# A change to a kernel

A Trainium2 kernel in raw Bass. Each change is traced through the code before it is run; then its result is given, and at the end why.

## The inputs

From the reference program:

~~~python
D_MODEL = 1024
BATCH = 1
SEQ = 256
DEPTH = 2
N_MIXERS = 2
N_RWKV_LAYERS = (DEPTH + 1) // 2
N_DSA_LAYERS = DEPTH // 2
N_META = 16
D_FF = 2816
NORM_EPS = 1e-6
HEAD_DIM = 64
ROPE_DIM = HEAD_DIM // 4
ROPE_THETA = 500000.0
RWKV_HEADS = D_MODEL // HEAD_DIM
D_DECAY_LORA = 64
D_AAA_LORA = 64
D_GATE_LORA = 160
RWKV_LN_EPS = 64e-5
ATT_HEADS = D_MODEL // HEAD_DIM
ATT_KV_HEADS = 4
ATT_GROUP = ATT_HEADS // ATT_KV_HEADS
IDX_HEADS = 8
IDX_DIM = 64
TOPK_MAX = 256
Q_BLOCK = 128
ATT_Q_W = ATT_HEADS * HEAD_DIM
ATT_KV_W = ATT_KV_HEADS * HEAD_DIM
IDX_Q_W = IDX_HEADS * IDX_DIM
ATT_SPLITS = (ATT_Q_W, ATT_Q_W + ATT_KV_W, ATT_Q_W + 2 * ATT_KV_W,
              ATT_Q_W + 2 * ATT_KV_W + IDX_Q_W, ATT_Q_W + 2 * ATT_KV_W + IDX_Q_W + IDX_DIM)
ATT_IN_W = ATT_Q_W + 2 * ATT_KV_W + IDX_Q_W + IDX_DIM + IDX_HEADS
DEPTH_2 = 1
RET_HEADS = 4
RET_DV = D_MODEL // RET_HEADS
RET_DK = RET_DV // 2
RET_CHUNK = 128
SC_WIDTH = D_MODEL
CONV_WIDTH = 3
NSA_DH = 64
WINDOW = 512
def setup_inputs(seed=0):
    out = dict(first_inputs(seed))
    for name, value in second_inputs(seed + 1).items():
        if name != "x":
            out[name + "_2"] = value
    return out
def setup_inputs(seed=0):
    import zlib
    import numpy as np
    out = dict(_drawn_inputs(seed))
    spreads = {}
    factors = {'rk_w1': 2.879,
     'rk_w2': 3.019,
     'rk_k_k': 2.696,
     'at_q_g': 8.0,
     'at_k_g': 8.0,
     'attn_norm_w_2': 3.171,
     'ret_norm_w_2': 39.097,
     'nsa_cmp_pos_2': 200.0,
     'ffn_norm_w_2': 15.925,
     'final_norm_w_2': 20.354,
     'nsa_cmp_w1_2': 3.472,
     'nsa_cmp_w2_2': 3.124}
    for name, (base, spread) in spreads.items():
        noise = np.random.default_rng([zlib.crc32(name.encode()), seed]).standard_normal(out[name].shape)
        drawn = base * np.exp(spread * noise) if base else spread * noise
        out[name] = __import__('jax').numpy.asarray(drawn.astype(out[name].dtype))
    for name, factor in factors.items():
        out[name] = (out[name] * factor).astype(out[name].dtype)
    return out
~~~

## The kernel

This version passes the check below. Parts that the changes do not touch are left out, as marked.

~~~python
from contextlib import ExitStack
import numpy as np
import concourse.bass as bass
from concourse import mybir
ALU = mybir.AluOpType
ACT = mybir.ActivationFunctionType
F32 = mybir.dt.float32
F32R = mybir.dt.float32r
AX_X = mybir.AxisListType.X
P = 128
D = 1024
DT = D // P
SEQ = 256
N_META = 16
T = SEQ + N_META
CHUNKS = [(0, N_META), (N_META, P), (N_META + P, P)]
HD = 64
FF = 2816
FT = FF // P
N_CMP = 15
RING = 6
PER = 16
# ... lines 23 to 25 left out
LEVELS = 7
NEG = -1e30
STAGES = [
# ... lines 29 to 42 left out
def stage_starts():
    starts, at = [], 0
    for name, kt, nt in STAGES:
        if name in ("ffn", "ffn2"):
            at = -(-at // PER) * PER
        starts.append(at)
        at += kt * nt
    return starts, -(-at // PER)
STARTS, N_SLOTS = stage_starts()
PARAMS = {}
def _param(name, columns):
    PARAMS[name] = (sum(c for _, c in PARAMS.values()), columns)
for _n, _c in (("norm", 48), ("mix", 48), ("w0", 8), ("a0", 8), ("k_k", 8), ("k_a", 8), ("r_k", 8),
               ("lnx_g", 8), ("lnx_b", 8), ("q_g", 1), ("k_g", 1), ("norm2", 8), ("ret_norm", 8),
               ("sc_conv", 24), ("cmp_pos", 32), ("ffn_norm2", 8), ("ffn_conv", 132), ("final", 8)):
    _param(_n, _c)
N_PARAM = sum(c for _, c in PARAMS.values())
CONSTS = {}
# ... lines 61 to 67 stand in the diff
N_CONST = sum(int(np.prod(s)) for _, s in CONSTS.values())
EPS_RMS, EPS_LNX, EPS_RET = range(3)
def constants():
    c = {n: np.zeros((P,) + s, np.float32) for n, (_, s) in CONSTS.items()}
    r = np.arange(P)
    c["ident"][:] = np.eye(P)
# ... lines 74 to 77 left out
            for d in range(half):
                c[name][base + d + half, base + d] = -1
                c[name][base + d, base + half + d] = 1
    for n in range(LEVELS):
# ... lines 82 to 87 stand in the diff
    for t0, _ in CHUNKS:
        c["reset"][:, t0] = 0
    inv = (np.float32(500000.0) ** (-np.arange(0, 16, 2, dtype=np.float32) / 16)).astype(np.float32)
    ang = (np.arange(T, dtype=np.float32)[:, None] * inv).astype(np.float32)
    d = r % HD
    c["cos"][:] = np.where(d[:, None] < 16, np.cos(ang).T[d % 8], 1)
    c["sin"][:] = np.where(d[:, None] < 16, np.sin(ang).T[d % 8], 0)
    theta = (np.float32(10000.0) ** (-np.linspace(0, 1, 64, dtype=np.float32))).astype(np.float32)
    ang = (np.arange(SEQ, dtype=np.float32)[:, None] * theta).astype(np.float32)
    c["ret_cos"][:] = np.cos(ang).T[r % 64]
    c["ret_sin"][:] = np.sin(ang).T[r % 64]
    for n, (t0, size) in enumerate(CHUNKS):
# ... lines 100 to 113 left out
def build(nc, stream, x_in, params, consts, decay, out):
    with ExitStack() as ctx:
# ... lines 116 to 119 left out
        S = Semaphores()
        place = [-(-nc.sbuf_base // 32) * 32]
        def at_next(name, shape, dtype=F32):
            t = nc.alloc_sbuf_tensor_at(name, shape, dtype, offset=place[0])
            place[0] += -(-int(np.prod(shape[1:])) * 4 // 32) * 32
            return t
        X = at_next("X", [P, DT, T])
        wring = at_next("wring", [P, RING, PER * P])
        par = at_next("par", [P, N_PARAM])
        con = at_next("con", [P, N_CONST])
        rms = at_next("rms", [P, 2, T])
        small = at_next("small", [P, 704])
        shared = place[0]
        H = at_next("H", [P, DT, T])
        T0 = at_next("T0", [P, DT, T])
# ... lines 135 to 141 stand in the diff
        in_high = at_next("in_high", [P, DT, T], F32R)
        in_low = at_next("in_low", [P, DT, T], F32R)
        hid_high = at_next("hid_high", [P, FT, T], F32R)
        hid_low = at_next("hid_low", [P, FT, T], F32R)
        normed = at_next("normed", [P, DT, T])
        silu_out = at_next("silu_out", [P, 2, T])
        hidden = at_next("hidden", [P, 2, T])
        conv_in = at_next("conv_in", [P, 2, 2, T])
        conv_out = at_next("conv_out", [P, 2, 2, T])
        ps = ctx.enter_context(nc.psum_tensor("ps", [P, 8, 512], F32))
        def const(name):
            at, shape = CONSTS[name]
            v = con[:, at:at + int(np.prod(shape))]
            return v.rearrange("p (a b) -> p a b", a=shape[0]) if len(shape) == 2 else v
        def param(name, n=0):
            at = PARAMS[name][0] + 8 * n
            return par[:, at:at + 8]
        def column(name, n=0):
            at = PARAMS[name][0] + n
            return par[:, at:at + 1]
        def eps(n):
            at = CONSTS["eps"][0] + n
            return con[:, at:at + 1]
        def carve(owner, *shapes):
            at, views = 0, []
            for shape in shapes:
                n = int(np.prod(shape))
                v = owner[:, at:at + n]
                if len(shape) == 2:
                    v = v.rearrange("p (a b) -> p a b", a=shape[0])
                if len(shape) == 3:
                    v = v.rearrange("p (a b c) -> p a b c", a=shape[0], b=shape[1])
                if len(shape) == 4:
                    v = v.rearrange("p (a b c d) -> p a b c d", a=shape[0], b=shape[1], c=shape[2])
                views.append(v)
                at += n
            assert at <= owner.shape[1], at
# ... lines 179 to 187 stand in the diff
            group, (2, T), (2, T), (6, HD), (2, 4, T), (3, 4, P), (4, 256), (2, 12), (2, 4), (2, 4), (2, 4),
            (16, 4 * N_CMP))
        (ns_gate, ns_cmp_hid, ns_cmp_k, ns_cmp_v, ns_kc, ns_vc, ds_wi, ds_top) = carve(
# ... lines 191 to 193 left out
        ret_decay = T1[:, :, :].rearrange("p a t -> p (a t)")[:, 0:2048]
        DSA_STEPS = [(c, c, t0, C, 0, at_kg[:, 0, 0:t0 + C], T1[:, c, 0:t0 + C],
                      [(k0, KC, at_vg[0:KC, kc, :]) for kc, (k0, KC) in enumerate(CHUNKS[:c + 1])], True, True)
                     for c, (t0, C) in enumerate(CHUNKS)]
        NSA_STEPS = []
        for c in range(2):
            t0, keys = N_META + c * P, (c + 1) * P
            NSA_STEPS.append((3 * c, c, t0, P, 0, ns_kc[:, :], const("neg_cmp")[:, c, :],
                              [(0, N_CMP, ns_vc[0:N_CMP, :])], True, False))
            for b in range(2):
                NSA_STEPS.append((3 * c + 1 + b, c, t0, P, 1 + b, at_kg[:, b, N_META:N_META + keys],
                                  const("neg")[:, 1 + c, N_META:N_META + keys],
# ... lines 206 to 211 stand in the diff
        for name, kt, nt in STAGES:
            tiles_before.append(len(owners))
            act_before.append(n_act)
# ... lines 215 to 226 left out
        def slot_of_ffn(n):
            return any(0 <= n - STARTS[i] // PER < FFN_SLOTS for i, st in enumerate(STAGES) if st[0] in ("ffn", "ffn2"))
        FFN_STAGES = [i for i, st in enumerate(STAGES) if st[0] in ("ffn", "ffn2")]
        FFN_NORMS = (0, 2, 3, 5, 7)
        def stage_number(name, nth=0):
            return [i for i, s in enumerate(STAGES) if s[0] == name][nth]
# ... lines 233 to 236 left out
        def _(sp):
            sp.dma_start(con[:, :], consts).then_inc(S["consts_loaded"], 16)
            sp.dma_start(par[:, :], params).then_inc(S["consts_loaded"], 16)
# ... lines 240 to 272 left out
        def _(pe):
# ... lines 274 to 319 left out
            def linear(name, rhs, nth=0, size=T, before_k=None):
                s = stage_number(name, nth)
                _, kt, nt = STAGES[s]
# ... lines 323 to 326 left out
            def feed_forward(f, size=T, tokens=slice(0, T)):
# ... lines 328 to 333 left out
                def pair(turn, p):
                    for half in range(2):
                        if conv:
                            value, step, name = a + 2 * (p - 2) + half + 1, 2 * RING, "act_emptied"
                        elif half == 0:
                            value, step, name = a + p - 1, RING, "act_emptied"
                        else:
                            value, step, name = d + p - 1, RING, "dve_emptied"
                        pe.wait_ge(S[name], value if turn is None else turn * step + value)
# ... lines 343 to 376 left out
            def per_tile(weights, source, banks, size, done):
                for i, bank in enumerate(banks):
                    mm = pe.matmul(ps[:, bank, 0:size], weights, source(i), start=True, stop=True)
                mm.then_inc(S[done], 1)
# ... lines 381 to 464 stand in the diff
                    if n == 0:
                        pe.wait_ge(S[pre + "_staged"], g + 1)
                    else:
                        pe.wait_ge(S[pre + "_biased"], g * count + n)
                    settle(C)
# ... lines 470 to 474 left out
                def values(n, c, t0, C, _, keys, bias, parts, first, last):
                    pe.wait_ge(S[pre + "_probs"], g * count + (n + 1))
                    settle(C)
                    for kc, (k0, KC, _) in enumerate(parts):
                        for h in range(4):
                            mm = pe.transpose(ps[0:KC, 4 + kc, h * P:h * P + C], at_p[0:C, n % 2, h, k0:k0 + KC],
                                              ident[0:C, 0:C])
                    mm.then_inc(S[pre + "_turned_probs"], 1)
                    pe.wait_ge(S[pre + "_probs_copied"], g * count + (n + 1))
                    if first:
                        pe.wait_ge(S[pre + "_o_copied"], g * chunks + (c + 1))
                    settle(C)
                    for h in range(4):
                        p, u = HD * (h % 2), h // 2
                        for kc, (k0, KC, v) in enumerate(parts):
# ... lines 490 to 501 left out
            full = slice(0, T)
# ... lines 503 to 506 left out
            for i, (name, buf) in enumerate((("rk_r", T0), ("rk_k", T2), ("rk_v", T0))):
# ... lines 508 to 510 left out
            linear("rk_w1", lambda k: T2[:, k, :])
# ... lines 512 to 518 left out
            linear("rk_g1", lambda k: T2[:, k, :])
            pe.wait_ge(S["act_emptied"], owners[tiles_done("rk_g1") - 1][1])
            linear("rk_g2", lambda k: rk_lora[:, 2 + k, :])
            pe.wait_ge(S["rk_kk_squared"], 1)
            pe.wait_ge(S["act_emptied"], owners[tiles_done("rk_g2") - 1][1])
            per_tile(head_ones, lambda i: T1[:, i, :], range(8), T, "rk_kk_summed")
            pe.wait_ge(S["rk_bonus_in"], 1)
# ... lines 526 to 533 stand in the diff
            pe.wait_ge(S["rk_y_squared"], 1)
            per_tile(head_ones, lambda i: T1[:, i, :], range(8), T, "rk_y_var")
            pe.wait_ge(S["rk_out_ready"], 1)
            linear("rk_o", lambda k: T0[:, k, :])
# ... lines 538 to 555 left out
            for c, (t0, C) in enumerate(CHUNKS):
                for j in range(2):
                    pe.transpose(ps[0:C, c, j * P:(j + 1) * P], A[:, 12 + j, t0:t0 + C], ident)
                mm = pe.transpose(ps[0:C, c, 2 * P:3 * P], A[:, 19, t0:t0 + C], ident)
            mm.then_inc(S["ds_turned"], 1)
            pe.wait_ge(S["ds_turned_copied"], 1)
            for n, (t0, C) in enumerate(CHUNKS[1:]):
# ... lines 563 to 660 left out
        def _(act):
            def copy(o, i, scale=1.0):
                return act.activation(o, i, ACT.Copy, scale=scale)
# ... lines 664 to 691 left out
            def feed_forward(f, size=T, tokens=slice(0, T)):
# ... lines 693 to 696 left out
                for k in range(DT):
                    act.wait_ge(S["normed_ready"], DT * f + k + 1)
                    copy(in_high[:, k, tokens], normed[:, k, tokens]).then_inc(S["in_high_ready"], 1)
                high_parts(f, 1)
                def pair(turn, p):
                    after = lambda value, step: value if turn is None else turn * step + value
                    if conv:
                        act.wait_ge(S["conved"], after(2 * p + 2, 2 * RING))
                        for half in range(2):
                            act.wait_ge(S["linear_ready"], after(base + 2 * p + half + 1, 2 * RING))
                            copy(conv_in[:, p % 2, half, TB], ps[:, (base + 2 * p + half) % 4, 0:SEQ]
# ... lines 708 to 722 left out
                    pair(None, p)
                with act.Fori(0, FT // RING) as turn:
                    for p in range(alone, alone + RING):
# ... lines 726 to 749 stand in the diff
                chunks = steps[-1][1] + 1
                def exponentials(n, c, t0, C, _, keys, *rest):
                    act.wait_ge(S[pre + "_max"], g * count + (n + 1))
                    for h in range(4):
                        row = at_p[0:C, n % 2, h, 0:keys.shape[1]]
                        ins = act.activation(row, row, ACT.Exp, bias=at_max[0:C, n % 2, h:h + 1],
                                             accum_out=at_sum[0:C, n % 2, h:h + 1])
                    ins.then_inc(S[pre + "_exp"], 1)
                def copies(n, c, t0, C, _, keys, bias, parts, first, last):
                    act.wait_ge(S[pre + "_turned_probs"], g * count + (n + 1))
                    for kc, (k0, KC, _) in enumerate(parts):
                        ins = copy(at_pt[0:KC, kc, :, 0:C],
                                   ps[0:KC, 4 + kc, :].rearrange("p (a t) -> p a t", a=4)[:, :, 0:C])
                    ins.then_inc(S[pre + "_probs_copied"], 1)
                    if last:
                        act.wait_ge(S[pre + "_o_ready"], g * chunks + (c + 1))
# ... lines 766 to 771 left out
            full = slice(0, T)
# ... lines 773 to 786 left out
            act.activation(T1[:, :, :], T1[:, :, :], ACT.Sqrt).then_inc(S["rk_kk_rooted"], 1)
            act.wait_ge(S["rk_logs_ready"], 1)
            act.activation(T1[:, :, :], T1[:, :, :], ACT.Exp).then_inc(S["rk_exps_ready"], 1)
            act.activation(A[:, 24:32, :], T2[:, :, :], ACT.Exp).then_inc(S["rk_exps_ready"], 1)
            act.drain()
            act.activation(T2[:, :, :], T2[:, :, :], ACT.Exp, scale=-1.0).then_inc(S["rk_exps_ready"], 1)
# ... lines 793 to 800 stand in the diff
            norm(2, T, full)
            feed_forward(1)
            norm(3, T, full)
# ... lines 804 to 806 left out
            for n, (first, count) in enumerate(((20, 8), (28, 4))):
                act.wait_ge(S["ds_summed"], n + 1)
                act.activation(A[:, first:first + count, :], ps[:, 0:count, 0:T], ACT.Sqrt, bias=eps(EPS_RMS),
                               scale=1.0 / HD).then_inc(S["ds_rooted"], 1)
            act.wait_ge(S["ds_turned"], 1)
            for c, (t0, C) in enumerate(CHUNKS):
                ins = copy(at_vtm[0:C, c, :], ps[0:C, c, 0:256])
                if c:
                    ins = copy(ds_wi[:, c - 1, :], ps[:, c, 256:264], scale=8 ** -0.5 * HD ** -0.5)
            ins.then_inc(S["ds_turned_copied"], 1)
# ... lines 817 to 822 left out
            def put_ds(g, t0, C):
                return copy(T2[:, bass.ds(g * 2, 2), t0:t0 + C],
# ... lines 825 to 833 left out
            copy(ret_vt.rearrange("p c j v -> p (c j v)"), ps[:, 0:4, :].rearrange("p a b -> p (a b)")
                 ).then_inc(S["ret_v_copied"], 1)
            act.wait_ge(S["ret_o_ready"], 1)
            copy(A[:, 40:48, TB], ps[:, :, 0:SEQ]).then_inc(S["ret_o_copied"], 1)
# ... lines 838 to 849 left out
            for c in range(2):
                copy(at_vtm[:, 2 * c:2 * c + 2, :], ps[:, 4 + c, :].rearrange("p (a v) -> p a v", a=2))
                ins = copy(ns_gate[:, c, :], ps[:, 6, c * P:c * P + 48])
            ins.then_inc(S["ns_turned_copied"], 1)
# ... lines 854 to 872 left out
        def _(pool):
# ... lines 874 to 890 left out
        def _(dve):
            def tt(o, a, b, op):
                return dve.tensor_tensor(o, a, b, op)
# ... lines 894 to 897 left out
            def tokens_of(v, n):
                return v.unsqueeze(1).to_broadcast([v.shape[0], n, v.shape[1]])
# ... lines 900 to 933 left out
            def conv_feed_forward(s):
                a = act_before[s]
                at = PARAMS["ffn_conv"][0]
# ... lines 937 to 964 left out
            def rk_prepare():
# ... lines 966 to 970 left out
                for i, m in enumerate((0, 2, 3, 1, 4, 5)):
                    if i >= 2:
                        dve.wait_ge(S["linear_ready"], tiles_done(names[i - 2]))
                    for k in range(DT):
                        stt((T0, T2)[i % 2][:, k, :], T1[:, k, :], param("mix", m)[:, k:k + 1], H[:, k, :],
                            ALU.mult, ALU.add).then_inc(S["rk_mixed"], 1)
# ... lines 977 to 980 left out
                tt(T1[:, :, :], T0[:, :, :], T0[:, :, :], ALU.mult).then_inc(S["rk_kk_squared"], 1)
                tt(T2[:, :, :], R, tiles_of(param("r_k"), DT, T), ALU.mult)
                dve.wait_ge(S["rk_kk_summed"], 1)
                dve.tensor_scalar(T1[:, :, :], ps[:, :, 0:T], 1e-24, None, ALU.max).then_inc(S["rk_kk_clamped"], 1)
# ... lines 985 to 988 left out
                dve.reciprocal(T1[:, :, :], T1[:, :, :])
                dve.drain()
                tt(T0[:, :, :], T0[:, :, :], T1[:, :, :], ALU.mult)
                dve.drain()
                tt(B, B, T0[:, :, :], ALU.mult)
                tt(T1[:, :, :], T2[:, :, :], K, ALU.mult).then_inc(S["rk_bonus_in"], 1)
                dve.tensor_scalar(W, W, -float(np.exp(-0.5)), None, ALU.mult)
                dve.drain()
                for k in range(DT):
                    dve.tensor_tensor_scan(T2[:, k, :], const("reset"), A[:, 24 + k, :], 0.0, ALU.mult, ALU.add)
# ... lines 999 to 1001 left out
                for c, (t0, C) in enumerate(CHUNKS):
                    dve.tensor_copy(rk_mid[:, c, :], T2[:, :, t0 + C // 2])
                dve.drain()
                for c, (t0, C) in enumerate(CHUNKS):
                    tt(T2[:, :, t0:t0 + C], T2[:, :, t0:t0 + C], tiles_of(rk_mid[:, c, :], DT, C), ALU.subtract)
                dve.drain()
                tt(T1[:, :, :], T2[:, :, :], W, ALU.subtract)
# ... lines 1009 to 1011 left out
                stt(T0[:, :, :], T0[:, :, :], -1.0, T1[:, :, :], ALU.mult, ALU.mult)
                dve.wait_ge(S["rk_exps_ready"], 2)
                tt(R, R, W, ALU.mult)
                for c, (t0, C) in enumerate(CHUNKS):
                    dve.tensor_copy(rk_end[:, c, :], A[:, 24:32, t0 + C - 1])
                dve.wait_ge(S["rk_exps_ready"], 3)
                tt(B, B, T2[:, :, :], ALU.mult)
                tt(K, K, T2[:, :, :], ALU.mult)
                dve.wait_ge(S["rk_exps_ready"], 4)
                dve.drain()
# ... lines 1022 to 1059 stand in the diff
                for i, src in enumerate((T0[:, bass.ds(g * 2, 2), :], A[:, bass.ds(g * 2, 2), :])):
                    dve.tensor_copy(rk_ar[:, :, i, :], src)
                for i, first in enumerate((32, 8, 16)):
                    dve.tensor_copy(rk_bkv[:, i, :, :], A[:, bass.ds(g * 2 + first, 2), :])
                dve.tensor_copy(rk_sc[:, :, :], rk_end[:, 0:2, bass.ds(g * 2, 2)])
                dve.drain()
                dve.sem_inc(S["rk_staged"], 1)
            def rk_finish():
                Y = A[:, 24:32, :]
                dve.wait_ge(S["rk_y_summed"], 1)
                stt(Y, ps[:, :, 0:T], -1.0 / HD, Y, ALU.mult, ALU.add)
                dve.drain()
                tt(T1[:, :, :], Y, Y, ALU.mult).then_inc(S["rk_y_squared"], 1)
                dve.wait_ge(S["rk_y_rooted"], 1)
                dve.reciprocal(T1[:, :, :], T1[:, :, :])
                dve.drain()
                tt(Y, Y, T1[:, :, :], ALU.mult)
                dve.drain()
                for k in range(DT):
                    dve.tensor_scalar(A[:, 24 + k, :], A[:, 24 + k, :], param("lnx_g")[:, k:k + 1],
                                      param("lnx_b")[:, k:k + 1], ALU.mult, ALU.add)
                dve.drain()
                tt(Y, Y, H[:, :, :], ALU.add)
                dve.drain()
                tt(T0[:, :, :], Y, A[:, 40:48, :], ALU.mult).then_inc(S["rk_out_ready"], 1)
            def rope(first, count, swapped):
                tt(T0[:, 0:count, :], ps[:, 0:count, 0:T], tokens_of(const("sin"), count), ALU.mult)
                x = A[:, first:first + count, :]
                tt(x, x, tokens_of(const("cos"), count), ALU.mult)
                dve.drain()
                tt(x, x, T0[:, 0:count, :], ALU.add).then_inc(S[swapped], 1)
            def attend(g, pre, steps, gates):
# ... lines 1092 to 1099 left out
                def weighted(n, c, t0, C, branch, keys, *rest):
# ... lines 1101 to 1108 left out
                    tt(p, p, inv.unsqueeze(2).to_broadcast([C, 4, nk]), ALU.mult).then_inc(S[pre + "_probs"], 1)
# ... lines 1110 to 1114 left out
            def ds_select(n):
                c = n + 1
                score, a, b = T2[:, 0, :], T2[:, 1, :], T2[:, 2, :]
                dve.wait_ge(S["ds_relu"], n + 1)
                dve.tensor_scalar(score, T0[:, 0, :], ds_wi[:, n, 0:1], None, ALU.mult)
                for h in range(1, 8):
                    dve.drain()
                    ins = stt(score, T0[:, h, :], ds_wi[:, n, h:h + 1], score, ALU.mult, ALU.add)
                ins.then_inc(S["ds_scored"], 1)
                dve.drain()
                tt(score, score, const("causal")[:, c, :], ALU.mult)
                dve.drain()
                tt(a, score, const("neg")[:, c, :], ALU.add)
                for _ in range(8):
# ... lines 1129 to 1134 left out
                stt(b, a, -2e38, const("causal")[:, c, :], ALU.is_lt, ALU.mult)
                dve.drain()
                dve.tensor_scalar(T1[:, c, :], b, -NEG, NEG, ALU.mult, ALU.add).then_inc(S["ds_selected"], 1)
            full = slice(0, T)
            dve.wait_ge(S["consts_loaded"], 32)
            norm(0, T, full, param("norm", 0))
            feed_forward(0)
            residual("ffn_out", 0, factor=0.5)
            norm(1, T, full, param("norm", 1))
# ... lines 1144 to 1151 stand in the diff
            feed_forward(stage_number("ffn", 1))
            residual("ffn_out", 1, factor=0.5)
            norm(3, T, full, param("norm", 3))
            feed_forward(stage_number("ffn", 2))
# ... lines 1156 to 1165 left out
            for n, (first, count) in enumerate(((0, 8), (8, 4), (14, 5))):
# ... lines 1167 to 1169 left out
            dve.tensor_copy(T1[:, 0, :], const("neg")[:, 0, :])
# ... lines 1171 to 1191 left out
            tt(A[:, 0:8, TB], A[:, 0:8, TB], T0[:, :, TB], ALU.add).then_inc(S["ret_roped"], 1)
# ... lines 1193 to 1210 left out
            for k in range(DT):
                ins = stt(T0[:, k, TB], A[:, 40 + k, TB], param("ret_norm")[:, k:k + 1], A[:, 16 + k, TB],
                          ALU.mult, ALU.mult)
            ins.then_inc(S["ret_y_ready"], 1)
            dve.wait_ge(S["act_emptied"], owners[tiles_done("ret_mg") - 1][1])
            tt(T2[:, :, TB], A[:, 0:8, TB], A[:, 8:16, TB], ALU.mult).then_inc(S["merged"], 1)
# ... lines 1217 to 1233 left out
            tt(T2[:, :, TB], T2[:, :, TB], A[:, 24:32, TB], ALU.add).then_inc(S["merged"], 1)
            dve.wait_ge(S["act_emptied"], owners[tiles_done("nsa_in") - 1][1])
            for kv in range(2):
                if kv:
                    dve.wait_ge(S["linear_ready"], tiles_done("cmp_k1"))
                for half in range(2):
                    p = slice(HD * half, HD * half + HD)
                    for m0 in range(2):
                        for g in range(4):
                            src = A[p, 8 + 4 * kv + g, TB].rearrange("p (c l) -> p l c", l=16)
                            o = ns_blk[p, 8 * m0:8 * m0 + 8, g * N_CMP:(g + 1) * N_CMP]
                            at = PARAMS["cmp_pos"][0] + 16 * kv + 8 * m0
                            pos = par[p, at:at + 8].unsqueeze(2).to_broadcast([HD, 8, N_CMP])
                            ins = tt(o, src[:, half::2, m0:m0 + N_CMP], pos, ALU.add)
                ins.then_inc(S["ns_blocks"], 1)
            dve.wait_ge(S["ns_turned_copied"], 1)
            for c in range(2):
                at = CONSTS["any_cmp"][0] + c
# ... lines 1252 to 1270 left out
            tt(T2[:, :, TB], T2[:, :, TB], A[:, 0:8, TB], ALU.add).then_inc(S["merged"], 1)
# ... lines 1272 to 1276 left out
def weight_stream(inp):
# ... lines 1278 to 1291 left out
    at = inp["at_w_in"][0]
# ... lines 1293 to 1333 left out
    for name, (_, n) in PARAMS.items():
# ... lines 1335 to 1355 left out
~~~

## The check

Each version is built for the chip and then run in the instruction-level simulator with its race detector on. The run must end, and the outputs must be finite and agree with the reference within bounds. A version can fail by a data race, a semaphore race, a deadlock, NaN or inf, wrong values, a read of memory that it has not written, or a refusal by the build. The simulator fills memory that was never written with NaN and refuses most reads of bytes that still belong to an earlier tile.

## Change 1, to the kernel above

~~~diff
--- before.py
+++ after.py
@@ -61,7 +61,7 @@
 def _const(name, *shape):
     CONSTS[name] = (sum(int(np.prod(s)) for _, s in CONSTS.values()), shape)
 for _n, _s in (("ident", (P,)), ("ones", (P,)), ("head_ones", (P,)), ("rope_swap", (P,)), ("ret_swap", (P,)),
-               ("level", (LEVELS, P)), ("tri", (2, P)), ("reset", (T,)), ("cos", (T,)), ("sin", (T,)),
+               ("level", (LEVELS, P)), ("level_0t", (P,)), ("tri", (2, P)), ("reset", (T,)), ("cos", (T,)), ("sin", (T,)),
                ("ret_cos", (SEQ,)), ("ret_sin", (SEQ,)), ("causal", (3, T)), ("neg", (3, T)),
                ("neg_cmp", (2, N_CMP)), ("any_cmp", (2,)), ("eps", (3,))):
     _const(_n, *_s)
@@ -82,6 +82,7 @@
         m = 1 << n
         t, s = r[:, None], r[None, :]
         c["level"][:, n] = (t // (2 * m) == s // (2 * m)) & (t // m % 2 == 1) & (s // m % 2 == 0)
+    c["level_0t"][:] = c["level"][:, 0].T
     c["tri"][:, 0] = r[:, None] < r[None, :]
     c["tri"][:, 1] = r[:, None] <= r[None, :]
     c["reset"][:] = 1
@@ -135,7 +136,7 @@
         T1 = at_next("T1", [P, DT, T])
         T2 = at_next("T2", [P, DT, T])
         A = at_next("A", [P, 48, T])
-        group = at_next("group", [P, 7744])
+        group = at_next("group", [P, 9664])
         place[0] = shared
         w_high = at_next("w_high", [P, SPLIT_RING, HALF * P], F32R)
         w_low = at_next("w_low", [P, SPLIT_RING, HALF * P], F32R)
@@ -179,9 +180,15 @@
             return views
         ident, ones, head_ones = const("ident"), const("ones"), const("head_ones")
         rope_swap, ret_swap, level, tri = const("rope_swap"), const("ret_swap"), const("level"), const("tri")
-        (rk_ar, rk_bkv, rk_tm, rk_lb, rk_lk, rk_x, rk_xt, rk_ym, rk_z, rk_sa, rk_s, rk_sc) = carve(
-            group, (2, 2, T), (3, 2, T), (6, P), (4, 2, P), (4, 2, P), (4, P), (4, P), (4, P), (4, HD), (4, HD),
-            (2, HD), (2, 2))
+        RK_ORDER = (1, 2, 0)
+        RK_LEVELS = [C.bit_length() - 1 for _, C in CHUNKS]
+        rk_ar, rk_bkv, rk_s, rk_sc, *rest = carve(
+            group, (2, 2, T), (3, 2, T), (2, 2, HD), (2, 2), *[(6, P)] * 3, *[(4, 2, C) for _, C in CHUNKS] * 2)
+        rk_tm, rk_lb, rk_lk = rest[0:3], rest[3:6], rest[6:9]
+        rest = carve(T1[:, :, :].rearrange("p a t -> p (a t)"), *[(4, C) for _, C in CHUNKS] * 2)
+        rk_x, rk_xt = rest[0:3], rest[3:6]
+        *rk_ym, rk_z, rk_sa = carve(T2[:, :, :].rearrange("p a t -> p (a t)"), *[(4, C) for _, C in CHUNKS],
+                                    (4, HD), (4, HD))
         rk_mid, rk_mid_exp, rk_end = carve(small, (3, 8), (3, 8), (3, 8))
         (rk_lora,) = carve(group, (4, T))
         (at_q, at_kg, at_vg, at_p, at_pt, at_vtm, at_gg, at_max, at_sum, at_inv, ns_blk) = carve(
@@ -206,6 +213,10 @@
                                   [(kc * P, P, at_vg[:, 2 * kc + b, :]) for kc in range(c + 1)], False, b == 1))
         block = ctx.enter_context(nc.Block())
         TB = slice(N_META, T)
+        def rk_level_bank(c, i):
+            C = CHUNKS[c][1]
+            bank, at = ((6 + i // 2, i % 2 * 256), (i, 0), (3 + i, 0))[c]
+            return ps[0:C, bank, at:at + 4 * C].rearrange("p (q t) -> p q t", q=4)
         EMPTIED_BY = {"rk_o": "dve", "at_o": "dve", "mix_out": "dve", "ffn_out": "dve", "cmp_v2": "act"}
         tiles_before, act_before, dve_before, owners = [], [], [], []
         n_act = n_dve = 2
@@ -381,84 +392,87 @@
             def settle(C):
                 if C < 32:
                     pe.sem_inc(S["few_rows_waited"], 1)
-            def rk_chunk(g, c, t0, C, lv, lx):
-                step = g * 3 + (c + 1)
+            rk_heads = [(2 * par + u, par, u, HD * par) for par in range(2) for u in range(2)]
+            def rk_products(g, j, c):
+                t0, C = CHUNKS[c]
                 now = slice(t0, t0 + C)
-                heads = [(2 * par + u, par, u, HD * par) for par in range(2) for u in range(2)]
-                nl = C.bit_length() - 1
-                if c == 0:
-                    pe.wait_ge(S["rk_staged"], g + 1)
+                if j:
+                    pe.wait_ge(S["rk_tm_copied"], g * 3 + j)
                 settle(C)
                 for i in range(3):
                     for u in range(2):
                         n = 2 * i + u
                         mm = pe.transpose(ps[0:C, n // 4, n % 4 * P:(n % 4 + 1) * P], rk_bkv[:, i, u, now], ident)
                 mm.then_inc(S["rk_turned"], 1)
-                pe.wait_ge(S["rk_y_copied"], step)
-                if c:
-                    pe.wait_ge(S["rk_state_ready"], g * 2 + c)
-                settle(C)
-                for i, bank in ((0, 2), (1, 4)):
-                    for q, par, u, p in heads:
+                for i, bank in ((0, (2, 6)[j % 2]), (1, 4)):
+                    if i and j:
+                        pe.wait_ge(S["rk_masked"], g * 6 + 2 * j)
+                        settle(C)
+                    for q, par, u, p in rk_heads:
                         o = ps[0:C, bank + par, u * 256:(u + 1) * 256].rearrange("p (a t) -> p a t", a=2)[:, :, 0:C]
                         mm = pe.matmul(o, rk_bkv[p:p + HD, i, u, now], rk_ar[p:p + HD, u, :, now],
                                        start=True, stop=True)
-                mm.then_inc(S["rk_products_ready"], 1)
-                pe.wait_ge(S["rk_masked"], step)
-                pe.wait_ge(S["rk_tm_copied"], step)
+                    mm.then_inc(S["rk_products_ready"], 1)
+            def rk_under(g, c, n):
+                C, nl = CHUNKS[c][1], RK_LEVELS[c]
+                if n:
+                    pe.wait_ge(S[f"rk_x{c}_added"], g * (2 * nl - 1) + (2 * n - 1))
+                    settle(C)
+                for q in range(4):
+                    mm = pe.matmul(rk_level_bank(c, 0)[:, q, :], rk_lb[c][0:C, q, 0, :],
+                                   rk_x[c][0:C, q, :] if n else ident[0:C, 0:C], start=True, stop=True)
+                mm.then_inc(S[f"rk_under{c}_ready"], 1)
+            def rk_merge(g, c, n):
+                C, nl = CHUNKS[c][1], RK_LEVELS[c]
+                pe.wait_ge(S[f"rk_x{c}_added"], g * (2 * nl - 1) + 2 * n)
+                pe.wait_ge(S[f"rk_under{c}_masked"], g * (nl - 1) + n)
                 settle(C)
-                for n in range(nl):
-                    if n:
-                        pe.wait_ge(S["rk_x_ready"], g * 15 + (lx + n))
-                        settle(C)
-                    for q in range(4):
-                        x = rk_x[0:C, q, 0:C] if n else ident[0:C, 0:C]
-                        mm = pe.matmul(ps[0:C, 2, q * P:q * P + C], rk_lb[0:C, q, 0, 0:C], x, start=True, stop=True)
-                    mm.then_inc(S["rk_lx_ready"], 1)
-                    pe.wait_ge(S["rk_lx_masked"], g * 18 + (lv + n + 1))
-                    if n:
-                        pe.wait_ge(S["rk_xt_ready"], g * 18 + (lv + n))
-                    settle(C)
-                    for q in range(4):
-                        xt = rk_xt[0:C, q, 0:C] if n else ident[0:C, 0:C]
-                        y, eye = rk_ym[0:C, q, 0:C], ident[0:C, 0:C]
-                        if n < nl - 1:
-                            o = ps[0:C, 0, q * P:q * P + C]
-                            pe.matmul(o, xt, y, start=True, stop=False)
-                            pe.matmul(o, xt, eye, start=False, stop=True)
-                        o = ps[0:C, 1, q * P:q * P + C]
-                        pe.matmul(o, y, xt, start=True, stop=False)
-                        mm = pe.matmul(o, eye, xt, start=False, stop=True)
-                    mm.then_inc(S["rk_xx_ready"], 1)
-                for q, par, u, p in heads:
-                    o = ps[0:C, 4 + par, u * HD:(u + 1) * HD]
+                for q in range(4):
+                    xt, y = rk_xt[c][0:C, q, :], rk_ym[c][0:C, q, :]
+                    if n < nl - 1:
+                        pe.matmul(rk_level_bank(c, 1)[:, q, :], xt, y, start=True, stop=True)
+                    mm = pe.matmul(rk_level_bank(c, 2)[:, q, :], y, xt, start=True, stop=True)
+                mm.then_inc(S[f"rk_merge{c}_ready"], 1)
+            def rk_state(g, c):
+                t0, C = CHUNKS[c]
+                step = g * 3 + (c + 1)
+                now = slice(t0, t0 + C)
+                tm, lb, lk = rk_tm[c], rk_lb[c], rk_lk[c]
+                if c:
+                    pe.wait_ge(S["rk_state_ready"], g * 2 + c)
+                for q, par, u, p in rk_heads:
+                    o = ps[0:C, par, u * HD:(u + 1) * HD]
                     if c:
-                        pe.matmul(o, rk_ar[p:p + HD, u, 0, now], rk_s[p:p + HD, u, :], start=True, stop=False)
-                    mm = pe.matmul(o, rk_lk[0:C, q, 0, 0:C], rk_tm[0:C, 4 + u, p:p + HD], start=(c == 0), stop=True)
+                        pe.matmul(o, rk_ar[p:p + HD, u, 0, now], rk_s[p:p + HD, c - 1, u, :], start=True, stop=False)
+                    mm = pe.matmul(o, lk[0:C, q, 0, :], tm[0:C, 4 + u, p:p + HD], start=(c == 0), stop=True)
                 mm.then_inc(S["rk_z_ready"], 1)
                 pe.wait_ge(S["rk_z_copied"], step)
-                pe.wait_ge(S["rk_xt_ready"], g * 18 + (lv + nl))
+                pe.wait_ge(S[f"rk_x{c}_added"], (g + 1) * (2 * RK_LEVELS[c] - 1))
                 settle(C)
                 for q in range(4):
-                    mm = pe.matmul(ps[0:C, 6, q * HD:(q + 1) * HD], rk_xt[0:C, q, 0:C], rk_z[0:C, q, :],
+                    mm = pe.matmul(ps[0:C, 3, q * HD:(q + 1) * HD], rk_xt[c][0:C, q, :], rk_z[0:C, q, :],
                                    start=True, stop=True)
                 mm.then_inc(S["rk_sa_ready"], 1)
                 pe.wait_ge(S["rk_sa_copied"], step)
                 settle(0)
-                for q, par, u, p in heads:
-                    o = ps[p:p + HD, 2 + par, u * P:u * P + C]
-                    if c:
-                        pe.matmul(o, rk_s[p:p + HD, u, :], rk_ar[p:p + HD, u, 1, now], start=True, stop=False)
-                    pe.matmul(o, rk_sa[0:C, q, :], rk_lb[0:C, q, 1, 0:C], start=(c == 0), stop=False)
-                    mm = pe.matmul(o, rk_tm[0:C, 4 + u, p:p + HD], rk_lk[0:C, q, 1, 0:C], start=False, stop=True)
-                mm.then_inc(S["rk_y_ready"], 1)
                 if c < 2:
-                    for q, par, u, p in heads:
-                        o = ps[p:p + HD, 4 + par, u * HD:(u + 1) * HD]
-                        pe.matmul(o, rk_tm[0:C, u, p:p + HD], rk_sa[0:C, q, :], start=True, stop=False)
-                        mm = pe.matmul(o, rk_tm[0:C, 2 + u, p:p + HD], rk_tm[0:C, 4 + u, p:p + HD],
+                    for q, par, u, p in rk_heads:
+                        o = ps[p:p + HD, 6 + par, u * HD:(u + 1) * HD]
+                        pe.matmul(o, tm[0:C, u, p:p + HD], rk_sa[0:C, q, :], start=True, stop=False)
+                        mm = pe.matmul(o, tm[0:C, 2 + u, p:p + HD], tm[0:C, 4 + u, p:p + HD],
                                        start=False, stop=True)
                     mm.then_inc(S["rk_s_ready"], 1)
+                pe.wait_ge(S["rk_y_copied"], step)
+                if c == 0:
+                    pe.wait_ge(S["rk_x2_added"], (g + 1) * (2 * RK_LEVELS[2] - 1))
+                settle(0)
+                for q, par, u, p in rk_heads:
+                    o = ps[p:p + HD, 4 + par, u * P:u * P + C]
+                    if c:
+                        pe.matmul(o, rk_s[p:p + HD, c - 1, u, :], rk_ar[p:p + HD, u, 1, now], start=True, stop=False)
+                    pe.matmul(o, rk_sa[0:C, q, :], lb[0:C, q, 1, :], start=(c == 0), stop=False)
+                    mm = pe.matmul(o, tm[0:C, 4 + u, p:p + HD], lk[0:C, q, 1, :], start=False, stop=True)
+                mm.then_inc(S["rk_y_ready"], 1)
             def attend(g, pre, steps, o_bank):
                 count, chunks = len(steps), steps[-1][1] + 1
                 def logits(n, c, t0, C, _, keys, *rest):
@@ -526,8 +540,20 @@
             per_tile(head_ones, lambda i: T1[:, i, :], range(8), T, "rk_bonus_summed")
             pe.wait_ge(S["rk_prepared"], 1)
             with pe.Fori(0, 4) as g:
-                for c, (t0, C) in enumerate(CHUNKS):
-                    rk_chunk(g, c, t0, C, (0, 4, 11)[c], (0, 3, 9)[c])
+                pe.wait_ge(S["rk_staged"], g + 1)
+                for j, c in enumerate(RK_ORDER):
+                    rk_products(g, j, c)
+                pe.wait_ge(S["rk_masked"], g * 6 + 6)
+                pe.wait_ge(S["rk_tm_copied"], g * 3 + 3)
+                settle(0)
+                for n in range(LEVELS):
+                    chunks = [c for c in RK_ORDER if n < RK_LEVELS[c]]
+                    for c in chunks:
+                        rk_under(g, c, n)
+                    for c in chunks if n else ():
+                        rk_merge(g, c, n)
+                for c in range(3):
+                    rk_state(g, c)
             pe.wait_ge(S["rk_y_copied"], 13)
             pe.wait_ge(S["rk_state_ready"], 8)
             per_tile(head_ones, lambda i: A[:, 24 + i, :], range(8), T, "rk_y_summed")
@@ -726,24 +752,23 @@
                         pair(turn, p)
                 for i in range(FT + 2, FFN_SLOTS):
                     high_parts(f, i)
-            def rk_chunk(g, c, t0, C, lv):
+            def rk_turn(g, j, c):
+                C = CHUNKS[c][1]
+                act.wait_ge(S["rk_turned"], g * 3 + (j + 1))
+                copy(rk_tm[c][0:C, 0:4, :], ps[0:C, 0, :].rearrange("p (a t) -> p a t", a=4))
+                copy(rk_tm[c][0:C, 4:6, :], ps[0:C, 1, 0:256].rearrange("p (a t) -> p a t", a=2)
+                     ).then_inc(S["rk_tm_copied"], 1)
+            def rk_state(g, c):
+                t0, C = CHUNKS[c]
                 step = g * 3 + (c + 1)
-                act.wait_ge(S["rk_turned"], step)
-                copy(rk_tm[0:C, 0:4, :], ps[0:C, 0, :].rearrange("p (a t) -> p a t", a=4))
-                copy(rk_tm[0:C, 4:6, :], ps[0:C, 1, 0:256].rearrange("p (a t) -> p a t", a=2)
-                     ).then_inc(S["rk_tm_copied"], 1)
-                for n in range(C.bit_length() - 1):
-                    act.wait_ge(S["rk_xx_ready"], g * 18 + (lv + n + 1))
-                    copy(rk_xt[0:C, :, 0:C], ps[0:C, 1, :].rearrange("p (a t) -> p a t", a=4)[:, :, 0:C]
-                         ).then_inc(S["rk_xt_ready"], 1)
                 act.wait_ge(S["rk_sa_ready"], step)
-                copy(rk_sa[0:C, :, :], ps[0:C, 6, 0:256].rearrange("p (a t) -> p a t", a=4)
+                copy(rk_sa[0:C, :, :], ps[0:C, 3, 0:256].rearrange("p (a t) -> p a t", a=4)
                      ).then_inc(S["rk_sa_copied"], 1)
                 act.wait_ge(S["rk_y_ready"], step)
                 for par in range(2):
                     p = HD * par
                     ins = copy(A[p:p + HD, bass.ds(g * 2 + 24, 2), t0:t0 + C],
-                               ps[p:p + HD, 2 + par, 0:256].rearrange("p (a t) -> p a t", a=2)[:, :, 0:C])
+                               ps[p:p + HD, 4 + par, 0:256].rearrange("p (a t) -> p a t", a=2)[:, :, 0:C])
                 ins.then_inc(S["rk_y_copied"], 1)
             def attend(g, pre, steps, put):
                 count = len(steps)
@@ -793,8 +818,10 @@
             act.activation(rk_mid_exp[:, :, :], rk_mid[:, :, :], ACT.Exp).then_inc(S["rk_exps_ready"], 1)
             act.sem_inc(S["rk_y_copied"], 1)
             with act.Fori(0, 4) as g:
-                for c, (t0, C) in enumerate(CHUNKS):
-                    rk_chunk(g, c, t0, C, (0, 4, 11)[c])
+                for j, c in enumerate(RK_ORDER):
+                    rk_turn(g, j, c)
+                for c in range(3):
+                    rk_state(g, c)
             act.wait_ge(S["rk_y_var"], 1)
             act.activation(T1[:, :, :], ps[:, :, 0:T], ACT.Sqrt, bias=eps(EPS_LNX), scale=1.0 / HD
                            ).then_inc(S["rk_y_rooted"], 1)
@@ -1022,38 +1049,58 @@
                 tt(rk_end[:, 0:2, :], rk_end[:, 0:2, :], rk_mid_exp[:, 1:3, :], ALU.mult)
                 dve.drain()
                 dve.sem_inc(S["rk_prepared"], 1)
-            def rk_chunk(g, c, t0, C, lv):
+            def rk_mask(g, j, c):
+                C = CHUNKS[c][1]
+                mask = tri[0:C, :, 0:C].unsqueeze(1).to_broadcast([C, 4, 2, C])
+                for i, bank, o in ((0, (2, 6)[j % 2], rk_lb[c]), (1, 4, rk_lk[c])):
+                    dve.wait_ge(S["rk_products_ready"], g * 6 + (2 * j + i + 1))
+                    v = ps[0:C, bank:bank + 2, :].rearrange("p b (u a t) -> p (b u) a t", u=2, a=2)[:, :, :, 0:C]
+                    tt(o[0:C, :, :, :], v, mask, ALU.mult).then_inc(S["rk_masked"], 1)
+            def rk_first_level(g, chunks):
+                eye = lambda C: tokens_of(ident[0:C, 0:C], 4)
+                for c in chunks:
+                    C = CHUNKS[c][1]
+                    tt(rk_xt[c][0:C, :, :], rk_lb[c][0:C, :, 0, :], tokens_of(const("level_0t")[0:C, 0:C], 4),
+                       ALU.mult)
+                for c in chunks:
+                    C = CHUNKS[c][1]
+                    dve.wait_ge(S[f"rk_under{c}_ready"], g * RK_LEVELS[c] + 1)
+                    tt(rk_x[c][0:C, :, :], rk_level_bank(c, 0), tokens_of(level[0:C, 0, 0:C], 4), ALU.mult)
+                dve.drain()
+                for c in chunks:
+                    C = CHUNKS[c][1]
+                    for x in (rk_x[c][0:C, :, :], rk_xt[c][0:C, :, :]):
+                        tt(x, x, eye(C), ALU.add).then_inc(S[f"rk_x{c}_added"], 1)
+            def rk_level(g, n, chunks):
+                for c in chunks:
+                    C = CHUNKS[c][1]
+                    dve.wait_ge(S[f"rk_under{c}_ready"], g * RK_LEVELS[c] + (n + 1))
+                    tt(rk_ym[c][0:C, :, :], rk_level_bank(c, 0), tokens_of(level[0:C, n, 0:C], 4), ALU.mult
+                       ).then_inc(S[f"rk_under{c}_masked"], 1)
+                for c in chunks:
+                    C = CHUNKS[c][1]
+                    dve.wait_ge(S[f"rk_merge{c}_ready"], g * (RK_LEVELS[c] - 1) + n)
+                    for i, x in ((1, rk_x[c][0:C, :, :]), (2, rk_xt[c][0:C, :, :])):
+                        if i == 2 or n < RK_LEVELS[c] - 1:
+                            tt(x, rk_level_bank(c, i), x, ALU.add).then_inc(S[f"rk_x{c}_added"], 1)
+            def rk_state(g, c):
+                C = CHUNKS[c][1]
                 step = g * 3 + (c + 1)
-                nl = C.bit_length() - 1
-                dve.wait_ge(S["rk_products_ready"], step)
-                mask = tri[0:C, :, 0:C].unsqueeze(1).to_broadcast([C, 4, 2, C])
-                for bank, o in ((2, rk_lb), (4, rk_lk)):
-                    v = ps[0:C, bank:bank + 2, :].rearrange("p b (u a t) -> p (b u) a t", u=2, a=2)[:, :, :, 0:C]
-                    ins = tt(o[0:C, :, :, 0:C], v, mask, ALU.mult)
-                ins.then_inc(S["rk_masked"], 1)
-                for n in range(nl):
-                    dve.wait_ge(S["rk_lx_ready"], g * 18 + (lv + n + 1))
-                    tt(rk_ym[0:C, :, 0:C], ps[0:C, 2, :].rearrange("p (a t) -> p a t", a=4)[:, :, 0:C],
-                       tokens_of(level[0:C, n, 0:C], 4), ALU.mult).then_inc(S["rk_lx_masked"], 1)
-                    if n < nl - 1:
-                        dve.wait_ge(S["rk_xx_ready"], g * 18 + (lv + n + 1))
-                        dve.tensor_copy(rk_x[0:C, :, 0:C], ps[0:C, 0, :].rearrange("p (a t) -> p a t", a=4)[:, :, 0:C]
-                                        ).then_inc(S["rk_x_ready"], 1)
                 dve.wait_ge(S["rk_z_ready"], step)
-                dve.tensor_copy(rk_z[0:C, :, :].rearrange("p (b u) v -> p b (u v)", b=2), ps[0:C, 4:6, 0:P]
+                dve.tensor_copy(rk_z[0:C, :, :].rearrange("p (b u) v -> p b (u v)", b=2), ps[0:C, 0:2, 0:P]
                                 ).then_inc(S["rk_z_copied"], 1)
                 if c < 2:
                     dve.wait_ge(S["rk_s_ready"], g * 2 + (c + 1))
                     for par in range(2):
                         p = slice(HD * par, HD * par + HD)
-                        v = ps[p, 4 + par, 0:P].rearrange("p (u v) -> p u v", u=2)
+                        v = ps[p, 6 + par, 0:P].rearrange("p (u v) -> p u v", u=2)
                         scale = rk_sc[p, c, :].unsqueeze(2).to_broadcast([HD, 2, HD])
                         if c:
-                            tt(rk_s[p, :, :], v, rk_s[p, :, :], ALU.add)
+                            tt(rk_s[p, 1, :, :], v, rk_s[p, 0, :, :], ALU.add)
                             dve.drain()
-                            ins = tt(rk_s[p, :, :], rk_s[p, :, :], scale, ALU.mult)
+                            ins = tt(rk_s[p, 1, :, :], rk_s[p, 1, :, :], scale, ALU.mult)
                         else:
-                            ins = tt(rk_s[p, :, :], v, scale, ALU.mult)
+                            ins = tt(rk_s[p, 0, :, :], v, scale, ALU.mult)
                     ins.then_inc(S["rk_state_ready"], 1)
             def rk_stage(g):
                 dve.wait_ge(S["rk_y_copied"], g * 3 + 1)
@@ -1144,8 +1191,14 @@
             rk_prepare()
             with dve.Fori(0, 4) as g:
                 rk_stage(g)
-                for c, (t0, C) in enumerate(CHUNKS):
-                    rk_chunk(g, c, t0, C, (0, 4, 11)[c])
+                for j, c in enumerate(RK_ORDER):
+                    rk_mask(g, j, c)
+                dve.drain()
+                for n in range(LEVELS):
+                    (rk_level(g, n, [c for c in RK_ORDER if n < RK_LEVELS[c]]) if n else
+                     rk_first_level(g, RK_ORDER))
+                for c in range(3):
+                    rk_state(g, c)
             rk_finish()
             residual("rk_o")
             norm(2, T, full, param("norm", 2))
~~~

### Trace

**1. The hunks, in order.**
- Constants: `level_0t` of (P,), filled with the transpose of level 0.
- `group` goes from 7744 to 9664 floats.
- The carves: `rk_tm`, `rk_lb`, `rk_lk` become per chunk in `group`. `rk_x`, `rk_xt` move to T1. `rk_ym`, `rk_z`, `rk_sa` move to T2. `rk_s` gets two slots.
- `rk_level_bank`: chunk 1 on banks 0-2, chunk 2 on 3-5, chunk 0 on 6 (two halves) and 7.
- PE: `rk_products`, `rk_under`, `rk_merge`, `rk_state`, and a new loop order.
- ACT: `rk_turn`, `rk_state`.
- DVE: `rk_mask`, `rk_first_level`, `rk_level`, `rk_state`, and a new loop.

**2. Do the carves fit?** `group`: 1088+1632+256+4 = 2980, three tm of 768 give 5284, lb 128+1024+1024 gives 7460, lk gives 9636. That is at most 9664. T1: 2·(64+512+512) = 2176, exactly 8·272. T2: 1088+256+256 = 1600. The slices `rest[3:6]` and `rest[6:9]` pick lb and lk, because `*[...] * 2` repeats the whole list. All assertions hold.

**3. SBUF in bytes.** X 8704, wring 49152, par 374 floats padded to 1504, con 4915 floats padded to 19680, rms 2176, small 2816: `shared` is at 84032. H, T0, T1, T2 add 34816, A 52224, group 38656: 209728 past the base. The Trainium skill's SBUF page gives about 208 KiB usable, or 212992, leaving 3264 bytes. The base offset is not printed. The other overlay grows by only 512 bytes; `SPLIT_RING` and `HALF` are left out, so its total cannot be formed.

**4. Are T1 and T2 free in the loop?** T1's last prepared value feeds `stt(T0...)`. T2's last use is `tt(K, K, T2[:, :, :], ALU.mult)`. Both precede `rk_prepared` on DVE, with drains. ACT's in-place Exp on T2 is behind `rk_exps_ready` 3. PE's bonus reads of T1 come before its wait on `rk_prepared`, and DVE's first loop writes to T1 follow `rk_products_ready`. After the loop `rk_finish` uses Y, T1, H, T0 and A, and T1 is rewritten only after `rk_y_summed`. No live value is lost.

**5. Products, g = 0.** j=0 (chunk 1) transposes to banks 0,1, then writes banks 2,3 and 4,5. j=1 waits `rk_tm_copied` ≥ 1, writes 6,7, then waits `rk_masked` ≥ 2 before 4,5. j=2 writes 2,3 again; could DVE still be reading j=0's products there? The wait for 2 at j=1 already covers both of j=0's masks. Then ≥ 4 guards 4,5. `rk_products_ready` reaches 6 and DVE waits for 1..6. For g=3 the offsets are 18 and 9, which match 6 and 3 per group.

**6. Reuse across groups.** Dropping the old `rk_y_copied` wait before the products is the natural suspicion. PE now waits `rk_staged` ≥ g+1, which DVE posts only after `rk_y_copied` ≥ 3g+1, so banks 4,5 have been read. Banks 0,1 are covered by `rk_z_copied`, 3 by `rk_sa_copied`, 6,7 by `rk_state_ready` before chunk 2's z, and 2 by `rk_x1_added`. The same chain protects `rk_ar` and `rk_bkv` from restaging.

**7. Level 0.** PE first waits `rk_masked` 6 and `rk_tm_copied` 3, so banks 0, 3 and 6 are free. `rk_under` gives L, and DVE masks it into x. xt is lb times `level_0t`, the transpose of the same product. A drain stands between `rk_mask` and this read of lb, and another before the in-place identity add. The result I+Y and its transpose equals the old X+XY at X=I.

**8. Level counts.** For nl=7, `rk_x_added` gets 2, then 2 for each of n=1..5, then 1 at n=6: 13 = 2·7−1. Under waits 2n−1: n=1 needs 1 (x), n=6 needs 11 (x of n=5). Merge waits 2n: n=1 needs 2, n=6 needs 12. For nl=4 the total is 7, with merges at n=1,2,3. `rk_under_masked` and `rk_merge_ready` are nl−1 per group, and the waits use that multiplier. The last merge skips bank i=1 and DVE skips it under the same condition.

**9. Level hazards.** Chunk 0's under and its x product share bank 6. PE's next under there waits 2n+1, posted by DVE's x-add that read bank 6 at 256, while the xt read is in bank 7. The collision closes. `rk_ym` is rewritten only after the previous `rk_merge_ready`. The in-place adds have one PSUM and one SBUF input, within the PSUM page's limit of one PSUM tensor input. Reading x back is ordered through PE: x's increment precedes under, and xt's precedes merge.

**10. Order of waiting.** PE runs under for 1,2,0 and then merge for 1,2,0. DVE masks in that order and adds in that order, and at n≥4 both lists are [1,2]. No wait points forward in a cycle.

**11. State, chunk 0.** z goes to banks 0,1. Bank 0's last mask read is covered by merge's wait, and bank 1's last add by under n=6 waiting 11. sa goes to bank 3, whose mask was awaited for chunk 2. `rk_s` goes to 6,7 after `rk_x0_added` reaches 7. Is y on banks 4,5 racing DVE's last adds for chunk 2? `rk_x2_added` ≥ 13 is awaited for c==0, closing it.

**12. State, chunks 1 and 2.** `rk_s` results now precede y, so DVE may update the state while PE reads it for y. At c=1 DVE writes slot 1 while PE reads slot 0; at c=2 nothing is written. Chunk 2's z waits `rk_state_ready` ≥ 2g+2 and reads slot 1. The decay product (v+s0)·scale is unchanged, with its drain. `rk_sa` is overwritten by ACT only after the next `rk_sa_ready`, which follows y on PE; MATMULs complete in order per the TensorE page.

**13. Remaining.** PE exits on 13 copies and 8 states, as produced. The longer tail of `group` may overlay feed-forward buffers, but the printed feed-forward work is separated from the loop by the norms and residuals. `Semaphores` is left out, and twelve names replace five. The `settle` calls stand after the waits that precede sixteen-row matmuls.

**14. Weighing.** No count, bank or slot is left open. The riskiest new access is y's write to banks 4,5 while chunk 2's last adds may be running, closed by the `rk_x2_added` wait. The remaining doubt is the 3264 bytes of SBUF against an unseen base. The forecast is a pass.

Verdict before the run: it passes the check (chance of passing: 84 in 100).

### Result

The version passed the check.

## Why change 1 passed

A near version failed with a data race:

~~~text
PsumBankConflict: PSUM bank conflict (core 0): PE WRITE(ps) and the earlier Activation READ(ps) both use PSUM bank 0, partitions 0-31, and nothing orders them: the earlier instruction is Activation instruction #162 and engine PE is only synchronized with Activation instructions through #161.
Prior Instruction I-9818 : ACT Activation wait:S[rk_turned]>=R[Activation_tmp_9815] out=[dt.float32@group_60_set+2852:[[9536, 16], [1, 512]]] in=[dt.float32@ps_set:[[4096, 16], [1, 512]], 0, 1, 0] func=ActivationFunctionType.Copy 
[cut]
~~~

From that version to this one (the hunks that bear on the fault; 5 others are left out):

~~~diff
--- before.py
+++ after.py
@@ -545,4 +545,5 @@
                     rk_products(g, j, c)
                 pe.wait_ge(S["rk_masked"], g * 6 + 6)
+                pe.wait_ge(S["rk_tm_copied"], g * 3 + 3)
                 settle(0)
                 for n in range(LEVELS):
@@ -552,6 +553,4 @@
                     for c in chunks if n else ():
                         rk_merge(g, c, n)
-                pe.wait_ge(S["rk_tm_copied"], g * 3 + 3)
-                settle(0)
                 for c in range(3):
                     rk_state(g, c)
~~~

The tightest place is bank 0 at the handover from products to levels. The last trip, j=2 (chunk 0), transposes into banks 0 and 1, and ACT reads them back in `rk_turn`. The first level then has PE write `rk_level_bank(1, 0)`, which is bank 0. `rk_masked` says nothing about ACT's copies, and inside `rk_products` PE waits only for `rk_tm_copied` g*3+2. What orders the last copy is `pe.wait_ge(S["rk_tm_copied"], g * 3 + 3)` before the level loop.

The near version had that wait only after the loop. Its message fits: the ACT read waits on `rk_turned`, covers 16 partitions of bank 0 and writes at 2852, which is 1088+1632+128+4, the start of `rk_tm[0]` if `rk_s` had one slot there (that carve is not printed). PE was synchronized only through #161, the copy before it. The PE instruction is not named; likely it is chunk 1's `rk_under` at n=0.

The old `rk_chunk` had the same protection: `pe.wait_ge(S["rk_tm_copied"], step)` before its levels.

The deciding rule comes from the message and the PSUM page: two engines on one bank and quadrant must be ordered. By that page an overlap on the chip raises `PSUM_COLLISION`; not run.

The trace in hindsight. The forecast was right. Step 7 decided it: "PE first waits `rk_masked` 6 and `rk_tm_copied` 3, so banks 0, 3 and 6 are free" is the very order the near version lacked. Recounted: the carve total 9636, 209728 bytes with 3264 left, 13 and 7 `rk_x` increments, twelve semaphore names for five. Step 14 ranked y's write to banks 4,5 as riskiest; the run that failed shows bank 0 to have been the place. The pass settles the doubt over the unseen SBUF base for the build, and that the semaphores fitted. Steps 3 and 13 leaned on a value that is not printed (`sbuf_base`) and on left-out lines (`SPLIT_RING`, `HALF`, `Semaphores`) and said so.

To carry over. When a loop is split into phases that reuse PSUM banks, list for each bank the last reader on every engine, ACT's copies as well as DVE's masks, and find the wait that covers that reader's last read, directly or through another engine, before the next phase's first write.
